# A change to a kernel

A Trainium2 kernel in raw Bass for eight cores. Each change is traced through the code before it is run; then its result is given, and at the end why.

## The inputs

From the reference program:

~~~python
D_MODEL = 1024
BATCH = 16
SEQ = 2048
DEPTH = 1
CONV_WIDTH = D_MODEL
CONV_KERNEL = 31
GLA_HEADS = 4
GLA_KEY_DIM = D_MODEL // 2
GLA_VAL_DIM = D_MODEL
GLA_DK = GLA_KEY_DIM // GLA_HEADS
GLA_DV = GLA_VAL_DIM // GLA_HEADS
GATE_RANK = 16
GATE_TEMP = 16.0
CHUNK = 64
EPS = 1e-6
IN_SIZES = (CONV_WIDTH, CONV_WIDTH, CONV_WIDTH,
            GLA_KEY_DIM, GLA_KEY_DIM, GLA_VAL_DIM, GATE_RANK, GLA_VAL_DIM,
            D_MODEL, D_MODEL)
IN_SPLITS = tuple(int(s) for s in np.cumsum(IN_SIZES)[:-1])
IN_WIDTH = int(sum(IN_SIZES))
kernel_name = "hybrid_conformer_conv_gla_gated_merge"
def setup_inputs(seed: int = 0) -> dict:
    key = jax.random.key(seed)
    ks = jax.random.split(key, 16)
    f32 = jnp.float32
    nrm = lambda k, shape, scale: jax.random.normal(k, shape, f32) * scale
    L = DEPTH
    return {
        "x": jax.random.normal(ks[0], (BATCH, SEQ, D_MODEL), f32),
        "norm_g": 1.0 + nrm(ks[1], (L, D_MODEL), 0.02),
        "w_in": nrm(ks[2], (L, D_MODEL, IN_WIDTH), D_MODEL ** -0.5),
        "conv_w": nrm(ks[3], (L, CONV_KERNEL, CONV_WIDTH), CONV_KERNEL ** -0.5),
        "conv_b": nrm(ks[4], (L, CONV_WIDTH), 0.02),
        "conv_ln_g": 1.0 + nrm(ks[5], (L, CONV_WIDTH), 0.02),
        "conv_ln_b": nrm(ks[6], (L, CONV_WIDTH), 0.02),
        "w_conv_out": nrm(ks[7], (L, CONV_WIDTH, D_MODEL), CONV_WIDTH ** -0.5),
        "gate_w2": nrm(ks[8], (L, GATE_RANK, GLA_KEY_DIM), GATE_RANK ** -0.5),
        "gate_b": nrm(ks[9], (L, GLA_KEY_DIM), 0.1),
        "gla_norm_g": 1.0 + nrm(ks[10], (L, GLA_DV), 0.02),
        "w_gla_out": nrm(ks[11], (L, GLA_VAL_DIM, D_MODEL), GLA_VAL_DIM ** -0.5),
        "w_out": nrm(ks[12], (L, D_MODEL, D_MODEL), D_MODEL ** -0.5),
        "final_g": 1.0 + nrm(ks[13], (D_MODEL,), 0.02),
    }
~~~

## The kernel

This version passes the check below. Parts that the changes do not touch are left out, as marked.

~~~python
import numpy as np
from contextlib import ExitStack
import concourse.bass as bass
import concourse.mybir as mybir
from concourse.bass_utils import run_bass_kernel_spmd
F32 = mybir.dt.float32
BF16 = mybir.dt.bfloat16
AF = mybir.ActivationFunctionType
ALU = mybir.AluOpType
D = 1024
SEQ = 2048
NCORE = 8
# ... lines 13 to 17 left out
KTAPS = 31
U_CG = lambda c: 2 * c
U_CV = lambda c: 2 * c + 1
# ... lines 21 to 28 left out
U_WCO = lambda c: 64 + G_ORDER.index(("co", c))
U_MG = lambda c: 64 + G_ORDER.index(("mg", c))
U_WGO = lambda c: 64 + G_ORDER.index(("go", c))
U_WO = lambda half: 88 + 4 * half
# ... lines 33 to 46 left out
class Weights:
    def __init__(self, n_tiles):
# ... lines 49 to 54 left out
        self.stage, self.stage_use, self.engine, self.cast = {}, {}, {}, {}
# ... lines 56 to 59 left out
        for g in range(n):
            sl = self.slot[g]
            self.prev[g] = last.get(sl)
            self.stores_before[g] = stored.get(sl)
# ... lines 64 to 71 left out
            elif not self.built[g]:
                way = (sl, self.fresh[g])
                landed[way] = landed.get(way, 0) + 1
# ... lines 75 to 79 left out
class Queue:
# ... lines 81 to 83 left out
    def wait_ge(self, sem, value):
        if value > self.passed.get(sem.name, 0):
            self.e.wait_ge(sem, value)
            self.passed[sem.name] = value
def nth(t, per, i):
    return t * per + i + 1
# ... lines 90 to 93 left out
def conv_bank(c):
    return (1, 2, 3, 0)[c % 4]
# ... lines 96 to 103 left out
def build_nc(n_tiles=NT):
# ... lines 105 to 107 left out
    pp_d = nc.dram_tensor("pp", [128, 56], F32, kind="ExternalInput").ap()
# ... lines 109 to 113 left out
    with ExitStack() as es:
        def sb(name, shape, dt):
            return es.enter_context(nc.sbuf_tensor("sb_" + name, shape, dt))
        def ps(name, shape, dt):
            return es.enter_context(nc.psum_tensor("ps_" + name, shape, dt))
        def sem(name):
            return es.enter_context(nc.semaphore(name))
        wglr = sb("wglr", [128, 256], BF16)
        identb = sb("identb", [128, 128], BF16)
        maskb = sb("maskb", [128, 128], BF16)
        onesb = sb("onesb", [128, 128], BF16)
        scanm = sb("scanm", [128, 512], BF16)
        Gn = sb("Gn", [128, D], F32)
        Gf = sb("Gf", [128, D], F32)
        pp = sb("pp", [128, 56], F32)
        gw2 = sb("gw2", [128, 512], BF16)
        glr = sb("glr", [128, 512], BF16)
        wn = sb("wn", [128, NB, 1024], BF16)
        wf = sb("wf", [128, NS, 1024], F32)
# ... lines 133 to 141 stand in the diff
        atm = big[:, 10752:11776].rearrange("p (c t) -> p c t", c=2)
        kts = big[:, 11776:13824].rearrange("p (h s t) -> p h s t", h=4, s=4)
        U1 = sb("U1", [128, 8, T], F32)
        sgr = sb("sgr", [128, 4, D], BF16)
        vT = sb("vT", [128, 4, D], BF16)
        yb = sb("yb", [128, 8, T], BF16)
        qs = sb("qs", [128, 4, T], BF16)
        ks = sb("ks", [128, 4, T], BF16)
        Tst = sb("Tst", [128, 4, 256], F32)
        Rbf = sb("Rbf", [128, 2, 4, 256], BF16)
        ssx = sb("ssx", [128, 16], F32)
        sso = sb("sso", [128, 4, 4], F32)
        tail = sb("tail", [128, 4], F32)
        gar = sb("gar", [128, 4, 4], F32)
        FP = sb("FP", [128, 10, 512], F32)
        HL = sb("HL", [128, 2, 512], BF16)
        sel = sb("sel", [128, 2, 128], BF16)
        junk = sb("junk", [128, 256], BF16)
        pb = [ps("pb%d" % i, [128, 512], F32) for i in range(6)]
        pb6 = ps("pb6", [128, 1024], BF16)
        pb = pb + [pb6, ps("pb7", [128, 512], F32)]
        y4 = yb[:].rearrange("p (s a) t -> p s (a t)", s=4)
        HP = sgr[:].rearrange("p s (a t) -> p (s a) t", a=2)
        fsq = qs[:].rearrange("p (k a) t -> p k (a t)", k=2)
# ... lines 166 to 173 stand in the diff
        def halves(ap):
            return ap.rearrange("p (q n) -> p q n", q=2)
        W = Weights(n_tiles)
        def by_half(ap, k):
            return ap.rearrange("p (h k m) -> p h k m", h=4, k=2)[:, :, k, :]
        def slot(g):
            return wn[:, W.slot[g], :]
        MU, RS = 8, 9
        x4 = FP[:, 0:4, :].rearrange("p a t -> p (a t)")
        f4 = FP[:, 4:8, :].rearrange("p a t -> p (a t)")
# ... lines 184 to 193 left out
        p_xt, p_gi, p_gz, p_cg, p_cv, p_v = [sem("p_" + n) for n in ("xt", "gi", "gz", "cg", "cv", "v")]
        p_cm, p_st, p_fs, p_qk, p_gr = [sem("p_" + n) for n in ("cm", "st", "fs", "qk", "gr")]
        p_sc, p_kt, p_o, p_kv, p_ot = [sem("p_" + n) for n in ("sc", "kt", "o", "kv", "ot")]
        p_cz, p_mc, p_wco, p_mg, p_wgo, p_wo = [sem("p_" + n) for n in ("cz", "mc", "wco", "mg", "wgo", "wo")]
        a_sqx, a_xt, a_gi, a_gz, a_ln, a_th = [sem("a_" + n) for n in ("sqx", "xt", "gi", "gz", "ln", "th")]
        a_ex, a_v, a_cu, a_cs, a_rs, a_si = [sem("a_" + n) for n in ("ex", "v", "cu", "cs", "rs", "si")]
        a_gr, a_kt, a_sqo, a_ot, a_cz, a_mc = [sem("a_" + n) for n in ("gr", "kt", "sqo", "ot", "cz", "mc")]
        a_mg, a_sqf, a_wc, a_hi = [sem("a_" + n) for n in ("mg", "sqf", "wc", "hi")]
# ... lines 202 to 208 stand in the diff
        c_id, c_cst, c_pp, c_gn, c_gf = [sem("c_" + n) for n in ("id", "cst", "pp", "gn", "gf")]
        s_wn = [sem("wn%d" % i) for i in range(NB)]
        s_wq = [sem("wq%d" % i) for i in range(NB)]
        s_wf = [sem("wf%d" % i) for i in range(NS)]
        s_ws = [sem("ws%d" % i) for i in range(NSTORE)]
        s_x0 = [sem("x0%d" % i) for i in range(2)]
# ... lines 215 to 221 stand in the diff
                return (p_cv if uid % 2 else p_cg), nth(t, 8, uid // 2)
            if uid < 20:
                return p_v, nth(t, 8, 3)
            if uid < 28:
                return p_cm, nth(t, 8, uid - 20)
# ... lines 227 to 236 left out
            if uid < 88:
                for c in range(8):
                    for of, done in ((U_WCO, p_wco), (U_MG, p_mg), (U_WGO, p_wgo)):
                        if of(c) == uid:
                            return done, nth(t, 8, c)
            return p_wo, nth(t, 8, 4 * ((uid - 88) // 4) + 3)
        def wait_h(q, t):
            q.wait_ge(a_xt, nth(t, 4, 3))
# ... lines 245 to 247 left out
            return s_ws[k % NSTORE], 16 * (k // NSTORE + 1)
        def cast_done(g):
            return (a_wc if W.engine[g] == "A" else d_wc), W.cast[g]
        def tensor_program(e):
            q = Queue(e)
# ... lines 253 to 262 stand in the diff
                    q.wait_ge(*cast_done(g))
                elif W.built[g]:
                    q.wait_ge(d_bc, uid - U_CONV(0) + 1)
                else:
                    q.wait_ge((s_wq if W.fresh[g] else s_wn)[W.slot[g]], 16 * W.land[g])
                return slot(g)
            def project(t, uid, src, done, b):
                wap = weights(t, uid)
                for kc in range(8):
                    i = e.matmul(pb[b][:], lhsT=wap[:, kc * 128:(kc + 1) * 128], rhs=src[:, kc, :],
                                 start=(kc == 0), stop=(kc == 7))
                i.then_inc(done, 1)
# ... lines 275 to 280 stand in the diff
                q.wait_ge(d_hb, j + 1)
                open_bank(6, a_xt, j + 1)
                for c in range(8):
                    i = e.transpose(out=pb6[:, c * 128:(c + 1) * 128], in_=hb[:, s % 2, c * 128:(c + 1) * 128],
                                    identity=identb[:])
                i.then_inc(p_xt, 1)
            def gate_in(t):
# ... lines 288 to 290 left out
                open_bank(b, a_gi, t + 1)
                for kc in range(8):
                    p = kc % 4
                    i = e.matmul(pb[b][32 * p:32 * p + 32, :], lhsT=wglr[:, kc * 32:kc * 32 + 32],
                                 rhs=hT[:, t % 2, kc, :], start=(kc < 4), stop=(kc >= 4), tile_position=(0, 32 * p))
                i.then_inc(p_gi, 1)
            def gate_z(t):
                q.wait_ge(g_cst, 6)
                q.wait_ge(a_gi, t + 1)
                for h in range(4):
                    b = next_bank()
                    open_bank(b, a_gz, nth(t, 4, h))
                    e.matmul(pb[b][:], lhsT=gw2[:, h * 128:(h + 1) * 128], rhs=glr[:],
                             start=True, stop=True).then_inc(p_gz, 1)
# ... lines 305 to 314 stand in the diff
                    i = e.matmul(pb[b][:], lhsT=hT[:, t % 2, kc, s * 128:(s + 1) * 128],
                                 rhs=wap[:, (kc % 2) * 512:(kc % 2) * 512 + 512], start=(kc == 0), stop=(kc == 7))
                i.then_inc(done, 1)
            def values(t, half):
                for s in range(4):
# ... lines 320 to 322 left out
                    if half == 0 or s % 2 == 0:
                        open_bank(b, d_v, nth(t, 6, s if half == 0 else 4 + s // 2))
                    else:
                        open_bank(b, a_v, nth(t, 2, s // 2))
                    wide(t, U_V(half), s, p_v, b)
# ... lines 328 to 341 stand in the diff
                q.wait_ge(g_cst, 4)
                if p == 0:
                    open_bank(4, d_lo, t + 1)
                q.wait_ge(d_cc, nth(t, 8, 2 * p + 1))
                q.wait_ge(a_cs, nth(t, 8, 2 * p + 1))
                for k in range(4):
                    i = e.matmul(pb[4][32 * k:32 * k + 32, :], lhsT=onesb[:, 0:32], rhs=HP[:, 4 * (p % 2) + k, :],
                                 start=(p == 0), stop=(p == 3), tile_position=(0, 32 * k))
                i.then_inc(p_st, 1)
            def conv_means(t):
                q.wait_ge(g_sel, 5)
                for k, b, at in ((0, 5, 0), (1, 7, 2)):
                    open_bank(b, d_rs, nth(t, 3, at))
                    q.wait_ge(d_lo, t + 1)
                    i = e.matmul(pb[b][:], lhsT=sel[:, k, :], rhs=HL[:, 1, :], start=True, stop=True)
                i.then_inc(p_fs, 1)
            def scores(t, s):
                cs = slice(s * 128, (s + 1) * 128)
                q.wait_ge(d_qk, nth(t, 8, 7))
                open_bank(4, d_at, nth(t, 4, s))
                for h in range(4):
                    i = e.matmul(pb[4][:, h * 128:(h + 1) * 128], lhsT=ks[:, h, cs], rhs=qs[:, h, cs],
                                 start=True, stop=True)
                i.then_inc(p_sc, 1)
                open_bank(6, a_kt, nth(t, 4, s))
# ... lines 367 to 369 left out
            def attend(t, s):
# ... lines 371 to 375 left out
                open_bank(0, d_on, nth(t, 4, s))
                open_bank(1, d_on, nth(t, 4, s))
                for h in range(4):
                    o = pb[h // 2][:, (h % 2) * 256:(h % 2) * 256 + 256]
# ... lines 380 to 385 left out
                open_bank(2, d_T, nth(t, 16, 4 * s + 1))
                open_bank(3, d_T, nth(t, 16, 4 * s + 3))
                for h in range(4):
                    e.matmul(pb[2 + h // 2][:, (h % 2) * 256:(h % 2) * 256 + 256],
                             lhsT=kts[:, h, s, :], rhs=vT[:, s, h * 256:(h + 1) * 256],
                             start=True, stop=True).then_inc(p_kv, 1)
            def o_transposes(t, s):
                q.wait_ge(d_on, nth(t, 4, s))
                open_bank(6, a_ot, nth(t, 4, s))
# ... lines 395 to 398 left out
            def filler(t, i):
                b = next_bank()
                if i < 8:
                    open_bank(b, a_cz, nth(t, 8, i))
                    project_h(t, U_CZ(i), p_cz, b)
                else:
                    open_bank(b, a_mc, nth(t, 8, i - 8))
                    project_h(t, U_MC(i - 8), p_mc, b)
            def conv_out(t, c):
                b = next_bank()
                open_bank(b, d_wco, nth(t, 8, c))
                wap = weights(t, U_WCO(c))
                for kc in range(8):
                    q.wait_ge(d_cz, nth(t, 8, kc))
                    i = e.matmul(pb[b][:], lhsT=wap[:, kc * 128:(kc + 1) * 128], rhs=aconv[:, kc, :],
                                 start=(kc == 0), stop=(kc == 7))
                i.then_inc(p_wco, 1)
            def merge_gate(t, c):
                b = next_bank()
                open_bank(b, a_mg, nth(t, 8, c))
                project_h(t, U_MG(c), p_mg, b)
            def gla_out(t, c):
                b = next_bank()
                wait_agla(q, t)
                open_bank(b, d_wgo, nth(t, 8, c))
                project(t, U_WGO(c), agla, p_wgo, b)
            def out_part(t, half, s, b, k0, k1):
                for kc in range(k0, k1):
                    wap = weights(t, U_WO(half) + kc // 2)
                    q.wait_ge(g_yb, nth(t, 8, kc))
                    i = e.matmul(pb[b][:], lhsT=yb[:, kc, s * 128:(s + 1) * 128],
                                 rhs=wap[:, (kc % 2) * 512:(kc % 2) * 512 + 512], start=(kc == 0), stop=(kc == 7))
                if k1 == 8:
                    i.then_inc(p_wo, 1)
            def out_all(t, half, s):
                b = next_bank()
                open_bank(b, d_add, nth(t, 8, 4 * half + s))
# ... lines 436 to 438 left out
            for t in range(n_tiles):
# ... lines 440 to 450 left out
                for h in range(8):
                    b = conv_bank(h)
                    open_bank(b, d_qk, nth(t, 8, h))
                    project_h(t, U_Q(h) if h < 4 else U_K(h - 4), p_qk, b)
# ... lines 455 to 458 left out
                for i in range(8):
                    b = conv_bank(i)
                    if i == 7:
                        scores(t, 0)
                    open_bank(b, a_gr, nth(t, 8, i))
# ... lines 464 to 492 left out
                for s in range(2):
                    open_bank(b01[s], d_add, nth(t, 8, s))
# ... lines 495 to 503 left out
        def scalar_program(e):
# ... lines 505 to 508 left out
            def casts(t, uid):
                while turn_cast["next"] < len(W.staged) and W.staged[turn_cast["next"]] <= t * N_U + uid + LEAD:
# ... lines 511 to 519 left out
                    q.wait_ge(c_pp, 16)
                    for k in range(2):
                        i = e.activation(out=by_half(slot(g), k), in_=by_half(wf[:, W.stage[g], :], k), func=AF.Copy,
                                         scale=pp[:, 24 + k:25 + k])
# ... lines 524 to 532 left out
            def x_evict(t, s):
                q.wait_ge(p_xt, nth(t, 4, s))
                e.activation(out=hT[:, t % 2, :, s * 128:(s + 1) * 128],
                             in_=pb6[:].rearrange("p (c t) -> p c t", c=8), func=AF.Copy).then_inc(a_xt, 1)
            def gate_in(t):
                b = next_bank()
                q.wait_ge(p_gi, t + 1)
                e.activation(out=glr[:], in_=pb[b][:], func=AF.Copy).then_inc(a_gi, 1)
            def gate_z(t):
                q.wait_ge(c_pp, 16)
# ... lines 543 to 545 left out
                for h in range(4):
                    b = next_bank()
                    q.wait_ge(p_gz, nth(t, 4, h))
                    e.activation(out=FP[:, 4 + h, :], in_=pb[b][:], func=AF.Exp, scale=-1.0,
                                 bias=pp[:, 32 + h:33 + h]).then_inc(a_gz, 1)
                q.wait_ge(a_gz, nth(t, 4, 3))
                e.activation(out=f4, in_=f4, func=AF.Ln, bias=1.0).then_inc(a_ln, 1)
# ... lines 553 to 560 left out
            def filler(t, i):
                b = next_bank()
                if i < 8:
                    q.wait_ge(p_cz, nth(t, 8, i))
                    e.activation(out=halves(aconv[:, i, :]), in_=phases(pb[b][:]), func=AF.Silu).then_inc(a_cz, 1)
                else:
                    q.wait_ge(p_mc, nth(t, 8, i - 8))
                    e.activation(out=yb[:, i - 8, :], in_=pb[b][:], func=AF.Tanh, scale=0.5).then_inc(a_mc, 1)
            def o_evict(t, s):
                q.wait_ge(p_ot, nth(t, 4, s))
                e.activation(out=agla[:, :, s * 128:(s + 1) * 128], in_=pb6[:].rearrange("p (c t) -> p c t", c=8),
                             func=AF.Copy).then_inc(a_ot, 1)
            def conv_evict(t, c):
                b = conv_bank(c)
# ... lines 575 to 584 stand in the diff
                    q.wait_ge(p_st, nth(t, 4, c // 2 - 2))
                elif t > 0:
                    q.wait_ge(d_on, nth(t - 1, 4, 3))
                else:
                    q.wait_ge(d_bc, 8)
                    q.wait_ge(g_cst, 7)
                e.activation(out=HP[:, 4 * (c // 2 % 2) + 2 * (c % 2) + 1, :], in_=U1[:, c, :],
                             func=AF.Square).then_inc(a_cs, 1)
            def v_evict(t, s):
                q.wait_ge(p_v, nth(t, 8, 4 + s))
                e.activation(out=vT[:, s, 512:1024], in_=pb[value_bank(4 + s)][:], func=AF.Copy).then_inc(a_v, 1)
            def ln_silu(t, c):
                casts(t, U_Q(0) + c + (3 if c >= 4 else 0))
                q.wait_ge(d_lm, nth(t, 8, c))
                e.activation(out=U1[:, c, :], in_=U1[:, c, :], func=AF.Silu, scale=pp[:, 8 + c:9 + c],
                             bias=pp[:, 16 + c:17 + c]).then_inc(a_si, 1)
            def gate_r(t, i):
# ... lines 602 to 604 left out
                e.activation(out=sgr[:, i % 4, i // 4 * 512:i // 4 * 512 + 512], in_=pb[conv_bank(i)][:],
# ... lines 606 to 610 left out
            def o_squares(t, s):
                for h in range(4):
                    q.wait_ge(p_o, nth(t, 16, 4 * s + h // 2 * 2 + 1))
                    q.wait_ge(a_sqo, 16 * t + 4 * s + h)
                    e.activation(out=junk[:], in_=pb[h // 2][:, (h % 2) * 256:(h % 2) * 256 + 256],
# ... lines 616 to 621 left out
            for t in range(n_tiles):
                more = t + 1 < n_tiles
                for c in range(8):
                    casts(t, U_CG(c))
                    b = next_bank()
                    next_bank()
                    q.wait_ge(p_cg, nth(t, 8, c))
                    if c >= 2:
                        q.wait_ge(d_u, nth(t, 8, c - 2))
# ... lines 631 to 635 left out
                    e.activation(out=FP[:, 8 + c % 2, :], in_=pb[b][:], func=AF.Tanh, scale=0.5).then_inc(a_th, 1)
# ... lines 637 to 641 left out
                q.wait_ge(d_sub, nth(t, 4, 3))
                q.wait_ge(d_gar, nth(t, 3, 2))
                e.activation(out=f4, in_=x4, func=AF.Exp, scale=1.0 / 16.0)
                e.activation(out=x4, in_=x4, func=AF.Exp, scale=-1.0 / 16.0).then_inc(a_ex, 1)
                e.activation(out=gar[:], in_=gar[:], func=AF.Exp, scale=-1.0 / 16.0).then_inc(a_ex, 1)
                for s in range(4):
                    casts(t, U_V(0) + s)
                for c in range(8):
                    casts(t, U_CONV(c))
                    conv_evict(t, c)
                casts(t, U_V(1))
                conv_square(t, 0)
                conv_square(t, 1)
                casts(t, U_V(1) + 1)
                conv_square(t, 2)
                conv_square(t, 3)
                v_evict(t, 1)
                casts(t, U_V(1) + 2)
                conv_square(t, 4)
# ... lines 661 to 666 left out
                e.activation(out=HL[:, 0, :], in_=pb[4][:], func=AF.Copy, scale=pp[:, 36:37]).then_inc(a_hi, 1)
                q.wait_ge(d_rs, nth(t, 3, 2))
                e.activation(out=FP[:, RS, :], in_=FP[:, RS, :], func=AF.Ln, bias=pp[:, 30:31]).then_inc(a_rs, 1)
                q.wait_ge(a_rs, nth(t, 2, 0))
                e.activation(out=FP[:, RS, :], in_=FP[:, RS, :], func=AF.Exp, scale=-0.5).then_inc(a_rs, 1)
# ... lines 672 to 697 left out
                for c in range(8):
# ... lines 699 to 706 left out
                    e.activation(out=FP[:, c % 4, :], in_=pb[b][:], func=AF.Tanh, scale=0.5).then_inc(a_mg, 1)
# ... lines 708 to 731 left out
        def vector_program(e):
# ... lines 733 to 735 left out
            def constants():
                q.wait_ge(c_id, 16)
                e.tensor_copy(out=identb[:], in_=FP[:, 8, 0:128]).then_inc(d_cst, 1)
                q.wait_ge(c_pp, 16)
                e.tensor_scalar(out=pp[:, 32:36], in0=pp[:, 32:36], scalar1=-1.0, scalar2=0.0,
                                op0=ALU.mult, op1=ALU.add).then_inc(d_cst, 1)
            turn_cast = {"next": 0}
            def casts(t, uid):
                while turn_cast["next"] < len(W.staged) and W.staged[turn_cast["next"]] <= t * N_U + uid + LEAD:
# ... lines 745 to 753 left out
                    q.wait_ge(c_pp, 16)
                    for k in range(2):
                        i = e.tensor_scalar(out=by_half(slot(g), k), in0=by_half(wf[:, W.stage[g], :], k),
                                            scalar1=pp[:, 24 + k:25 + k], scalar2=1.0, op0=ALU.mult, op1=ALU.mult)
                    i.then_inc(d_wc, 1)
            def conv_weights(c):
# ... lines 760 to 764 left out
                e.tensor_tensor(out=slot(g).rearrange("p (k m q) -> p k m q", k=32, q=2),
                                in0=taps[:, c, :, :].unsqueeze(2).to_broadcast([128, 32, 16, 2]),
                                in1=delta.unsqueeze(1).unsqueeze(3).to_broadcast([128, 32, 16, 2]),
                                op=ALU.mult).then_inc(d_bc, 1)
            def x_norm(t, s):
# ... lines 770 to 774 left out
                e.scalar_tensor_tensor(out=hb[:, s % 2, :], in0=xin(t, s), scalar=ssx[:, col:col + 1],
                                       in1=Gn[:], op0=ALU.mult, op1=ALU.mult).then_inc(d_hb, 1)
            def glu(t, c):
                next_bank()
                b = next_bank()
                j = 8 * t + c
                q.wait_ge(a_th, j + 1)
                q.wait_ge(p_cv, j + 1)
# ... lines 783 to 791 stand in the diff
                e.tensor_tensor_scan(out=FP[:, 4 + h, :], data0=scanm[:], data1=FP[:, 4 + h, :], initial=0.0,
                                     op0=ALU.mult, op1=ALU.add).then_inc(d_sc, 1)
            def decay_sub(t, h):
                a = slice(4 * h, 4 * h + 4)
                q.wait_ge(d_sc, nth(t, 4, h))
# ... lines 797 to 800 left out
            def chunk_decays(t):
# ... lines 802 to 807 left out
                e.tensor_tensor(out=gar[:, :, 1:4], in0=ref[:, :, 1:4], in1=tl[:, :, 0:3],
                                op=ALU.add).then_inc(d_gar, 1)
                q.wait_ge(g_ms, 2 * (t // TPS + 1))
                e.tensor_tensor(out=gar[:, :, 0:1], in0=ref[:, :, 0:1], in1=tail[:].unsqueeze(2),
                                op=ALU.add).then_inc(d_gar, 1)
                q.wait_ge(d_gar, nth(t, 3, 1))
                e.tensor_copy(out=tail[:].unsqueeze(2), in_=tl[:, :, 3:4]).then_inc(d_gar, 1)
            def v_evict(t, half, s):
# ... lines 816 to 821 stand in the diff
                    q.wait_ge(p_st, nth(t, 4, c // 2 - 2))
                elif t > 0:
                    q.wait_ge(a_gr, nth(t - 1, 8, 7))
                else:
                    q.wait_ge(g_cst, 7)
                e.tensor_copy(out=HP[:, 4 * (c // 2 % 2) + 2 * (c % 2), :], in_=U1[:, c, :]).then_inc(d_cc, 1)
            def sums_rest(t):
# ... lines 829 to 831 left out
                e.tensor_tensor(out=HL[:, 1, :], in0=pb[4][:], in1=HL[:, 0, :], op=ALU.subtract).then_inc(d_lo, 1)
            def conv_stats(t):
                q.wait_ge(p_fs, t + 1)
                e.tensor_copy(out=FP[:, MU, :], in_=pb[5][:]).then_inc(d_rs, 1)
                q.wait_ge(d_rs, nth(t, 3, 0))
                e.tensor_tensor(out=FP[:, RS, :], in0=FP[:, MU, :], in1=FP[:, MU, :], op=ALU.mult).then_inc(d_rs, 1)
                q.wait_ge(d_rs, nth(t, 3, 1))
                e.tensor_tensor(out=FP[:, RS, :], in0=pb[7][:], in1=FP[:, RS, :], op=ALU.subtract).then_inc(d_rs, 1)
            def ln_scale(t, c):
                q.wait_ge(g_ln, nth(t, 8, c))
                q.wait_ge(a_rs, nth(t, 2, 1))
                e.tensor_tensor(out=U1[:, c, :], in0=U1[:, c, :], in1=FP[:, RS, :], op=ALU.mult).then_inc(d_lm, 1)
            def qk(t, h):
                b = conv_bank(h)
# ... lines 846 to 849 left out
                if h < 4:
                    e.scalar_tensor_tensor(out=qs[:, h, :], in0=pb[b][:], scalar=float(128 ** -0.5), in1=FP[:, h, :],
                                           op0=ALU.mult, op1=ALU.mult).then_inc(d_qk, 1)
                else:
                    e.tensor_tensor(out=ks[:, h - 4, :], in0=pb[b][:], in1=FP[:, h, :],
                                    op=ALU.mult).then_inc(d_qk, 1)
            def conv_gate(t, i):
                q.wait_ge(a_si, nth(t, 8, i))
                q.wait_ge(a_cz, nth(t, 8, i))
                e.tensor_tensor(out=aconv[:, i, :], in0=U1[:, i, :], in1=aconv[:, i, :],
                                op=ALU.mult).then_inc(d_cz, 1)
            def mask(t, s):
# ... lines 862 to 865 left out
                e.tensor_tensor(out=atm[:, s % 2, :].rearrange("p (h t) -> p h t", h=4),
                                in0=pb[4][:].rearrange("p (h t) -> p h t", h=4),
                                in1=maskb[:].unsqueeze(1).to_broadcast([128, 4, 128]),
                                op=ALU.mult).then_inc(d_at, 1)
            def state(t, s):
                q.wait_ge(a_ex, nth(t, 2, 1))
                for h in range(4):
# ... lines 873 to 876 left out
                    e.scalar_tensor_tensor(out=Tst[:, h, :], in0=Tst[:, h, :], scalar=gar[:, h, s:s + 1],
                                           in1=pb[2 + h // 2][:, (h % 2) * 256:(h % 2) * 256 + 256],
                                           op0=ALU.mult, op1=ALU.add).then_inc(d_T, 1)
            def o_norm(t, s):
# ... lines 881 to 884 left out
                for h in range(4):
                    i = e.scalar_tensor_tensor(out=on[:, s % 2, h * 256:(h + 1) * 256],
                                               in0=pb[h // 2][:, (h % 2) * 256:(h % 2) * 256 + 256],
                                               scalar=sso[:, s, h:h + 1], in1=sgr[:, s, h * 256:(h + 1) * 256],
                                               op0=ALU.mult, op1=ALU.mult)
                i.then_inc(d_on, 1)
            def conv_out(t, c):
# ... lines 892 to 899 left out
                e.scalar_tensor_tensor(out=phases(FP[:, 4 + c % 4, :]), in0=phases(yb[:, c, :]), scalar=1.0,
                                       in1=halves(pb[b][:]), op0=ALU.add, op1=ALU.mult).then_inc(d_wco, 1)
            def gla_out(t, c):
# ... lines 903 to 905 left out
                e.scalar_tensor_tensor(out=FP[:, c % 4, :], in0=FP[:, c % 4, :], scalar=1.0, in1=pb[b][:],
                                       op0=ALU.add, op1=ALU.mult).then_inc(d_wgo, 1)
            def add(t, half, s, b):
                q.wait_ge(s_xr[s], 16 * (t + 1))
                q.wait_ge(p_wo, nth(t, 8, 4 * half + s))
                e.scalar_tensor_tensor(out=U1[:, 2 * s + half, :], in0=pb[b][:], scalar=0.5,
                                       in1=U1[:, 2 * s + half, :], op0=ALU.mult, op1=ALU.add).then_inc(d_add, 1)
            def fin(t, s):
# ... lines 914 to 916 left out
                e.scalar_tensor_tensor(out=u1v(s), in0=u1v(s), scalar=ssx[:, col:col + 1], in1=Gf[:],
                                       op0=ALU.mult, op1=ALU.mult).then_inc(d_fin, 1)
# ... lines 919 to 922 left out
            for t in range(n_tiles):
                more = t + 1 < n_tiles
                if t > 0:
                    fin(t - 1, 2)
                for c in range(8):
                    casts(t, U_CG(c))
# ... lines 929 to 932 left out
                    if t > 0 and c == 0:
                        fin(t - 1, 3)
# ... lines 935 to 945 left out
                for s in range(4):
                    casts(t, U_V(0) + s)
                    if t == 0:
                        conv_weights(2 * s)
                    v_evict(t, 0, s)
                    if t == 0:
# ... lines 952 to 957 stand in the diff
                    conv_cast(t, 2 * s + 1)
                    if s % 2 == 0:
                        v_evict(t, 1, s)
                for h in range(8):
                    casts(t, U_Q(0) + h)
# ... lines 963 to 999 left out
                for s in range(2):
                    casts(t, U_WO(0) + 2 * s)
                    add(t, 0, s, next_bank())
# ... lines 1003 to 1005 left out
                for s in (2, 3):
                    casts(t, U_WO(0) + s)
                    add(t, 0, s, next_bank())
                for s in range(4):
                    casts(t, U_WO(1) + s)
                    add(t, 1, s, next_bank())
                    if s >= 2:
                        fin(t, s - 2)
                if not more:
                    fin(t, 2)
                    fin(t, 3)
        def pool_program(e):
# ... lines 1018 to 1040 left out
                    e.memset(sel[32 * k:32 * k + 32, k % 2, :], 1.0 / (16 * D)).then_inc(g_sel, 1)
            def sequence_start(t):
                if t > 0:
                    q.wait_ge(d_T, 16 * t)
                    q.wait_ge(d_gar, 3 * t)
                e.memset(Tst[:], 0.0).then_inc(g_ms, 1)
# ... lines 1047 to 1054 stand in the diff
                    q.wait_ge(d_u, 8 * t)
                    e.tensor_copy(out=uh[:, :, 0:15], in_=uh[:, :, 256:271]).then_inc(g_hs, 1)
            def small_weights():
                q.wait_ge(c_cst, 16)
                e.tensor_copy(out=wglr[:], in_=cst[:, 256:512]).then_inc(g_cst, 1)
                e.tensor_copy(out=gw2[:], in_=cst[:, 512:1024]).then_inc(g_cst, 1)
                e.tensor_copy(out=maskb[:], in_=cst[:, 128:256]).then_inc(g_cst, 1)
            def rsqrt_x(t, s):
                col = (4 * t + s) % 8
                q.wait_ge(c_pp, 16)
                q.wait_ge(a_sqx, nth(t, 4, s))
                e.tensor_scalar(out=ssx[:, col:col + 1], in0=ssx[:, col:col + 1], scalar1=1.0 / D, scalar2=EPS,
                                op0=ALU.mult, op1=ALU.add).then_inc(g_x0, 1)
                q.wait_ge(g_x0, nth(t, 4, s))
                e.tensor_tensor(out=ssx[:, col:col + 1], in0=ssx[:, col:col + 1], in1=pp[:, 26:27],
                                op=ALU.pow).then_inc(g_rx, 1)
            def state_bf16(t, s):
                j = 4 * t + s
                for h in range(4):
# ... lines 1074 to 1080 left out
                    e.tensor_scalar(out=Rbf[:, j % 2, h, :], in0=Tst[:, h, :], scalar1=gar[:, h, s:s + 1],
                                    scalar2=1.0, op0=ALU.mult, op1=ALU.mult).then_inc(g_rbf, 1)
            def rsqrt_o(t, s):
                q.wait_ge(a_sqo, nth(t, 16, 4 * s + 3))
                e.tensor_scalar(out=sso[:, s, :], in0=sso[:, s, :], scalar1=1.0 / 256, scalar2=EPS,
                                op0=ALU.mult, op1=ALU.add).then_inc(g_s0, 1)
                q.wait_ge(g_s0, nth(t, 4, s))
                e.tensor_tensor(out=sso[:, s, :], in0=sso[:, s, :], in1=pp[:, 26:30],
                                op=ALU.pow).then_inc(g_rso, 1)
            def merge(t, c):
                q.wait_ge(d_wco, nth(t, 8, c))
                q.wait_ge(d_wgo, nth(t, 8, c))
                e.tensor_tensor(out=yb[:, c, :], in0=FP[:, 4 + c % 4, :], in1=FP[:, c % 4, :],
                                op=ALU.add).then_inc(g_yb, 1)
            def rsqrt_f(t, s):
                col = 8 + (t * 4 + s) % 8
                q.wait_ge(a_sqf, nth(t, 4, s))
                e.tensor_scalar(out=ssx[:, col:col + 1], in0=ssx[:, col:col + 1], scalar1=1.0 / D, scalar2=EPS,
                                op0=ALU.mult, op1=ALU.add).then_inc(g_f0, 1)
                q.wait_ge(g_f0, nth(t, 4, s))
                e.tensor_tensor(out=ssx[:, col:col + 1], in0=ssx[:, col:col + 1], in1=pp[:, 26:27],
# ... lines 1102 to 1113 left out
            for t in range(n_tiles):
# ... lines 1115 to 1118 left out
                for c in range(8):
                    fetch(t, U_CV(c))
                fetch(t, U_Q(0) + 1)
                q.wait_ge(d_rs, nth(t, 3, 0))
                for c in range(8):
# ... lines 1124 to 1128 left out
                    e.tensor_tensor(out=U1[:, c, :], in0=U1[:, c, :], in1=FP[:, MU, :],
# ... lines 1130 to 1154 left out
        def sync_program(e):
# ... lines 1156 to 1182 left out
            def store_weights(at):
                while stored[0] < min(at + 2, EARLY):
                    g = stored[0]
                    stored[0] += 1
                    if W.keep[g]:
                        if W.built[g]:
                            q.wait_ge(d_bc, g - U_CONV(0) + 1)
# ... lines 1190 to 1196 left out
                        e.dma_start(out=w_b[g % N_U], in_=slot(g)).then_inc(s_ws[k % NSTORE], 16)
            def load_x(t, s):
                j = 4 * t + s
                r0 = t * T + s * 128
                if t > 0:
                    q.wait_ge(d_hb, j - 1)
# ... lines 1203 to 1218 stand in the diff
                    e.dma_start(out=U1[:, 2 * k:2 * k + 2, 256 * g:256 * g + 256],
                                in_=stg[g::2, k % 2, :, :, :].rearrange("p r c n -> p (r c) n")).then_inc(s_rm[k], 16)
            def load_residual(t, s):
                r0 = t * T + s * 128
                q.wait_ge(d_cz, nth(t, 8, 2 * s + 1))
                e.dma_start(out=u1v(s), in_=x_d[r0:r0 + 128, :]).then_inc(s_xr[s], 16)
            def store(t, s):
                r0 = t * T + s * 128
                q.wait_ge(d_fin, nth(t, 4, s))
                e.dma_start(out=out_d[r0:r0 + 128, :], in_=u1v(s)).then_inc(s_out[s], 16)
            load_x(0, 0)
            e.dma_start(out=FP[:, 8, 0:128], in_=cst_d[:, 0:128]).then_inc(c_id, 16)
            e.dma_start(out=pp[:], in_=pp_d).then_inc(c_pp, 16)
# ... lines 1232 to 1239 left out
            for t in range(n_tiles):
                more = t + 1 < n_tiles
                for c in range(8):
                    load_weights(t, U_CV(c))
                    if t > 0 and c == 0:
                        store(t - 1, 0)
                        store(t - 1, 1)
# ... lines 1247 to 1256 stand in the diff
                    regroup(t, k)
                    load_weights(t, U_CONV(2 * k + 2) - 1)
                for uid in range(U_V(1), U_CZ(0)):
                    load_weights(t, uid)
                for s in range(4):
# ... lines 1262 to 1285 left out
            block.gpsimd(pool_program)
            block.sync(sync_program)
    return nc
def _unit(W, col0, ncols, width):
    blk = np.zeros((1024, width), np.float32)
# ... lines 1291 to 1298 stand in the diff
    by_m = _conv_rows().reshape(128)
    for c in range(8):
        w[U_CG(c)] = _unit(w_in[:, o_cgate + c * 128 + by_m], 0, 128, 128)
        w[U_CV(c)] = _unit(w_in[:, o_cval + c * 128 + by_m], 0, 128, 128)
        w[U_CZ(c)] = _unit(w_in, o_cz + c * 128, 128, 128)
# ... lines 1304 to 1311 left out
        for uid, W, o in ((U_V(half), w_in, o_v), (U_GR(half), w_in, o_gr), (U_WO(half), w_out, 0)):
            w[uid:uid + 4] = _unit(W, o + 512 * half, 512, 512).reshape(128, 4, 1024).transpose(1, 0, 2)
    return w
def _const_tables():
    j = np.arange(128)[:, None]
    i = np.arange(128)[None, :]
    ident = (j == i).astype(np.float32)
    le = (j <= i).astype(np.float32)
    return np.concatenate([ident, le], axis=1).astype(np.float32)
def _prep_inputs(x, norm_g, w_in, conv_w, conv_b, conv_ln_g, conv_ln_b, w_conv_out,
                 gate_w2, gate_b, gla_norm_g, w_gla_out, w_out, final_g):
    f = lambda a: np.ascontiguousarray(np.asarray(a, dtype=np.float32))
    x = f(x)
    w = _pack_weights(f(w_in)[0], f(w_conv_out)[0], f(w_gla_out)[0], f(w_out)[0])
    pp = np.zeros((128, 56), np.float32)
    rows = np.arange(128)
    for c in range(8):
        for r in range(2):
            pp[:, 40 + 2 * c + r] = f(conv_b)[0][c * 128 + 2 * (rows // 2) + r]
    pp[:, 8:16] = f(conv_ln_g)[0].reshape(8, 128).T
    pp[:, 16:24] = f(conv_ln_b)[0].reshape(8, 128).T
    pp[:, 24:26] = f(gla_norm_g)[0].reshape(2, 128).T
    pp[:, 26:30] = -0.5
    pp[:, 30] = EPS
    pp[:, 36] = rows % 32 >= 16
    pp[:, 32:36] = f(gate_b)[0].reshape(4, 128).T
# ... lines 1338 to 1353 stand in the diff
    }
    xs = x.reshape(NCORE, TOK_CORE, D)
    return [dict(shared, x=np.ascontiguousarray(xs[c])) for c in range(NCORE)]
def kernel(x, norm_g, w_in, conv_w, conv_b, conv_ln_g, conv_ln_b, w_conv_out,
           gate_w2, gate_b, gla_norm_g, w_gla_out, w_out, final_g):
    in_maps = _prep_inputs(x, norm_g, w_in, conv_w, conv_b, conv_ln_g, conv_ln_b, w_conv_out,
# ... lines 1360 to 1362 left out
    out = np.stack([np.asarray(r["out"], dtype=np.float32) for r in res.results], axis=0)
    return out.reshape(16, SEQ, D)
~~~

## The check

Each version is built for the chip and then run in the instruction-level simulator with its race detector on. The run must end, and the outputs must be finite and agree with the reference within bounds. A version can fail by a data race, a semaphore race, a deadlock, NaN or inf, wrong values, a read of memory that it has not written, or a refusal by the build. The simulator fills memory that was never written with NaN and refuses most reads of bytes that still belong to an earlier tile. The race detector takes semaphore waits and drains, with what follows from them, as order. Queue order serves between TensorE's matmuls and transposes, except in the row-tile case below; on another engine it does not order a compute instruction's write after an earlier compute instruction's read, whatever the distance. It also counts as data races, when nothing orders them, two engines on one PSUM bank and 32-partition quadrant, reads included; two matmuls from different row tiles of one tiling mode into one bank and quadrant; and two Pool instructions in which different Q7 cores both read or both write the same 16 partitions, the cores being counted from each operand's start partition. A wait on an engine's compute instruction covers its earlier compute instructions. Most reads of SBUF or PSUM bytes last written under another tensor's name are refused, padding included.

## Change 1, to the kernel above

~~~diff
--- before.py
+++ after.py
@@ -133,9 +133,9 @@
         xa = sb("xa", [128, 2, D], F32)
         hb = sb("hb", [128, 2, D], BF16)
         hT = sb("hT", [128, 2, 8, T], BF16)
-        u = sb("u", [128, 4, 2, 2, 272], BF16)
+        u = sb("u", [128, 8, 2, 272], BF16)
         big = sb("big", [128, 8 * 4 * 544], BF16)
-        u8 = big[:].rearrange("p (k m n) -> p k m n", k=4, m=8)
+        u4 = big[:].rearrange("p (c m n) -> p c m n", c=8, m=4)
         aconv = big[:, 0:4096].rearrange("p (c t) -> p c t", c=8)
         agla = big[:, 4352:8448].rearrange("p (c t) -> p c t", c=8)
         on = big[:, 8704:10752].rearrange("p (c t) -> p c t", c=2)
@@ -166,8 +166,8 @@
         cst = sgr[:].rearrange("p s t -> p (s t)").bitcast(F32)
         taps = cst[:, 1024:1536].rearrange("p (c k q) -> p c k q", c=8, q=2)
         delta = cst[:, 1536:1552]
-        uh = u[:].rearrange("p k q c n -> p (k q c) n")
-        ur = u[:].rearrange("p k q c n -> p k q (c n)")
+        uh = u[:].rearrange("p c h n -> p (c h) n")
+        ur = u[:].rearrange("p c h n -> p c (h n)")
         stg = xa[:].rearrange("p s (r c n) -> p s r c n", r=2, c=2)
         def phases(ap):
             return ap.rearrange("p (n q) -> p q n", q=2)
@@ -202,7 +202,7 @@
         d_cst, d_hb, d_sc, d_sub, d_gar, d_u = [sem("d_" + n) for n in ("cst", "hb", "sc", "sub", "gar", "u")]
         d_v, d_cc, d_rs, d_lm, d_qk, d_at = [sem("d_" + n) for n in ("v", "cc", "rs", "lm", "qk", "at")]
         d_T, d_on, d_cz, d_wco, d_wgo, d_add = [sem("d_" + n) for n in ("T", "on", "cz", "wco", "wgo", "add")]
-        d_fin, d_wc, d_bc, d_lo = [sem("d_" + n) for n in ("fin", "wc", "bc", "lo")]
+        d_fin, d_wc, d_bc, d_lo, d_cu = [sem("d_" + n) for n in ("fin", "wc", "bc", "lo", "cu")]
         g_x0, g_rx, g_ms, g_hs, g_ln = [sem("g_" + n) for n in ("x0", "rx", "ms", "hs", "ln")]
         g_rbf, g_s0, g_rso, g_yb, g_f0, g_rf = [sem("g_" + n) for n in ("rbf", "s0", "rso", "yb", "f0", "rf")]
         g_cst, g_sel = sem("g_cst"), sem("g_sel")
@@ -215,7 +215,7 @@
         s_xa = [sem("xa%d" % i) for i in range(2)]
         s_xr = [sem("xr%d" % i) for i in range(4)]
         s_out = [sem("o%d" % i) for i in range(4)]
-        s_u8 = [sem("u8s%d" % i) for i in range(4)]
+        s_u4 = [sem("u4s%d" % i) for i in range(8)]
         s_rm = [sem("rm%d" % i) for i in range(4)]
         def unit_done(t, uid):
             if uid < 16:
@@ -253,10 +253,10 @@
             bank_free = {}
             turn = Turn()
             next_bank = turn.next
-            def open_bank(b, sem, value):
-                if b in bank_free:
-                    q.wait_ge(*bank_free[b])
-                bank_free[b] = (sem, value)
+            def open_bank(b, sem, value, *also):
+                for pair in bank_free.get(b, ()):
+                    q.wait_ge(*pair)
+                bank_free[b] = ((sem, value),) + also
             def weights(t, uid):
                 g = t * N_U + uid
                 if g in W.stage:
@@ -275,6 +275,17 @@
             def project_h(t, uid, done, b):
                 wait_h(q, t)
                 project(t, uid, hT[:, t % 2], done, b)
+            def project_phases(t, uid, done, b):
+                wait_h(q, t)
+                wap = weights(t, uid)
+                for r in range(2):
+                    for kc in range(8):
+                        k = kc * 128 + r * 64
+                        for f in range(2):
+                            i = e.matmul(pb[b][64 * f:64 * f + 64, 256 * r:256 * r + 256], lhsT=wap[:, k:k + 64],
+                                         rhs=phases(hT[:, t % 2, kc, :])[:, f, :], start=(kc == 0), stop=(kc == 7),
+                                         tile_position=(0, 64 * f))
+                i.then_inc(done, 1)
             def x_transposes(t, s):
                 j = 4 * t + s
                 q.wait_ge(d_cst, 1)
@@ -305,10 +316,10 @@
             def glu(t, c):
                 b = next_bank()
                 open_bank(b, a_th, nth(t, 8, c))
-                project_h(t, U_CG(c), p_cg, b)
+                project_phases(t, U_CG(c), p_cg, b)
                 b = next_bank()
                 open_bank(b, d_u, nth(t, 8, c))
-                project_h(t, U_CV(c), p_cv, b)
+                project_phases(t, U_CV(c), p_cv, b)
             def wide(t, uid, s, done, b):
                 for kc in range(8):
                     wap = weights(t, uid + kc // 2)
@@ -328,14 +339,14 @@
             def conv(t, c):
                 b = conv_bank(c)
                 wap = weights(t, U_CONV(c))
-                q.wait_ge(s_u8[c // 2], 128 * (t + 1))
-                open_bank(b, a_cu, nth(t, 8, c))
+                q.wait_ge(s_u4[c], 64 * (t + 1))
+                open_bank(b, a_cu, nth(t, 8, c), (d_cu, nth(t, 8, c)))
                 for r in range(2):
                     for j in range(4):
                         for g in range(4):
                             k = (4 * r + g) * 128 + j * 32
                             i = e.matmul(pb[b][32 * g:32 * g + 32, 256 * r:256 * r + 256], lhsT=wap[:, k:k + 32],
-                                         rhs=u8[:, c // 2, 4 * r + g, 272 * (c % 2) + 4 * j:272 * (c % 2) + 4 * j + 256], start=(j == 0), stop=(j == 3),
+                                         rhs=u4[:, c, g, 272 * r + 4 * j:272 * r + 4 * j + 256], start=(j == 0), stop=(j == 3),
                                          tile_position=(0, 32 * g))
                 i.then_inc(p_cm, 1)
             def conv_sums(t, p):
@@ -575,10 +586,8 @@
                 q.wait_ge(p_cm, nth(t, 8, c))
                 if c >= 4:
                     q.wait_ge(s_rm[c // 2 - 2], 32 * (t + 1))
-                for r in range(2):
-                    i = e.activation(out=stg[:, c // 2 % 2, r, c % 2, :], in_=pb[b][:, 256 * r:256 * r + 256],
-                                     func=AF.Identity, scale=0.5, bias=pp[:, 40 + 2 * c + r:41 + 2 * c + r])
-                i.then_inc(a_cu, 1)
+                e.activation(out=stg[:, c // 2 % 2, 0, c % 2, :], in_=pb[b][:, 0:256], func=AF.Identity, scale=0.5,
+                             bias=pp[:, 40 + 2 * c:41 + 2 * c]).then_inc(a_cu, 1)
             def conv_square(t, c):
                 q.wait_ge(s_rm[c // 2], 32 * (t + 1))
                 if c >= 4:
@@ -783,9 +792,9 @@
                 q.wait_ge(g_hs, t + 1)
                 q.wait_ge(g_cst, 3)
                 if t > 0:
-                    q.wait_ge(s_u8[c // 2], 128 * t)
-                e.scalar_tensor_tensor(out=u[:, c // 2, :, c % 2, 15:271], in0=phases(FP[:, 8 + c % 2, :]), scalar=1.0,
-                                       in1=phases(pb[b][:]), op0=ALU.add, op1=ALU.mult).then_inc(d_u, 1)
+                    q.wait_ge(s_u4[c], 64 * t)
+                e.scalar_tensor_tensor(out=u[:, c, :, 15:271], in0=halves(FP[:, 8 + c % 2, :]), scalar=1.0,
+                                       in1=halves(pb[b][:]), op0=ALU.add, op1=ALU.mult).then_inc(d_u, 1)
             def decay_scan(t, h):
                 q.wait_ge(a_ln, t + 1)
                 q.wait_ge(g_cst, 2)
@@ -816,6 +825,14 @@
                 q.wait_ge(p_v, nth(t, 8, 4 * half + s))
                 e.tensor_copy(out=vT[:, s, half * 512:(half + 1) * 512],
                               in_=pb[value_bank(4 * half + s)][:]).then_inc(d_v, 1)
+            def conv_evict(t, c):
+                b = conv_bank(c)
+                q.wait_ge(p_cm, nth(t, 8, c))
+                q.wait_ge(c_pp, 16)
+                if c >= 4:
+                    q.wait_ge(s_rm[c // 2 - 2], 32 * (t + 1))
+                e.tensor_scalar(out=stg[:, c // 2 % 2, 1, c % 2, :], in0=pb[b][:, 256:512], scalar1=0.5,
+                                scalar2=pp[:, 41 + 2 * c:42 + 2 * c], op0=ALU.mult, op1=ALU.add).then_inc(d_cu, 1)
             def conv_cast(t, c):
                 q.wait_ge(s_rm[c // 2], 32 * (t + 1))
                 if c >= 4:
@@ -952,6 +969,7 @@
                         conv_weights(2 * s + 1)
                 for c in range(8):
                     casts(t, U_CONV(c))
+                    conv_evict(t, c)
                 for s in range(4):
                     casts(t, U_V(1) + s)
                     conv_cast(t, 2 * s)
@@ -1047,8 +1065,8 @@
                 e.memset(tail[:], 0.0).then_inc(g_ms, 1)
             def halo(t):
                 if t > 0:
-                    for k in range(4):
-                        q.wait_ge(s_u8[k], 128 * t)
+                    for c in range(8):
+                        q.wait_ge(s_u4[c], 64 * t)
                 if t % TPS == 0:
                     e.memset(uh[:, :, 0:15], 0.0).then_inc(g_hs, 1)
                 else:
@@ -1203,16 +1221,16 @@
                     for k in range(4):
                         q.wait_ge(s_rm[k], 32 * t)
                 e.dma_start(out=xin(t, s), in_=x_d[r0:r0 + 128, :]).then_inc(x_landed(t, s)[0], 16)
-            def shift(t, k):
+            def shift(t, c):
                 q.wait_ge(g_hs, t + 1)
-                q.wait_ge(d_u, nth(t, 8, 2 * k + 1))
+                q.wait_ge(d_u, nth(t, 8, c))
                 if t > 0:
                     q.wait_ge(p_wgo, nth(t - 1, 8, 7))
-                for g in (0, 4, 1, 5, 2, 6, 3, 7):
-                    e.dma_start(out=u8[g::8, k, :, 0:540],
-                                in_=ur[:, k, g % 2, g // 2:g // 2 + 540]).then_inc(s_u8[k], 16)
+                for g in range(4):
+                    e.dma_start(out=u4[g::4, c, :, 0:540], in_=ur[:, c, g:g + 540]).then_inc(s_u4[c], 16)
             def regroup(t, k):
                 q.wait_ge(a_cu, nth(t, 8, 2 * k + 1))
+                q.wait_ge(d_cu, nth(t, 8, 2 * k + 1))
                 if t > 0:
                     q.wait_ge(s_out[k], 16 * t)
                 for g in range(2):
@@ -1247,10 +1265,10 @@
                         store(t - 1, 2)
                     if t > 0 and c == 1:
                         store(t - 1, 3)
-                    if c in (2, 4, 6):
-                        shift(t, c // 2 - 1)
+                    if c > 0:
+                        shift(t, c - 1)
                 load_weights(t, U_V(0))
-                shift(t, 3)
+                shift(t, 7)
                 for uid in range(U_V(0), U_CONV(0)):
                     load_weights(t, uid)
                 for k in range(4):
@@ -1291,8 +1309,8 @@
     blk[:, :ncols] = W[:, col0:col0 + ncols]
     return blk.reshape(8, 128, width).transpose(1, 0, 2).reshape(128, 8 * width)
 def _conv_rows():
-    ch, b = np.arange(16)[:, None], np.arange(8)[None, :]
-    return 2 * (16 * (b % 4) + ch) + b // 4
+    r, ch, m = np.arange(2)[:, None, None], np.arange(16)[None, :, None], np.arange(4)[None, None, :]
+    return 2 * (16 * m + ch) + r
 def _pack_weights(w_in, w_conv_out, w_gla_out, w_out):
     w = np.zeros((N_U, 128, 1024), np.float32)
     o_cval, o_cgate, o_cz, o_q, o_k, o_v, o_glr, o_gr, o_mc, o_mg = 0, 1024, 2048, 3072, 3584, 4096, 5120, 5136, 6160, 7184
@@ -1338,16 +1356,17 @@
     gw2 = np.zeros((128, 512), np.float32)
     for q in range(4):
         gw2[32 * q:32 * q + 16] = f(gate_w2)[0]
-    taps = np.zeros((16, 8, 8, 8, 4, 2), np.float32)
+    taps = np.zeros((2, 16, 4, 8, 2, 4, 4, 2), np.float32)
     cw = f(conv_w)[0].reshape(KTAPS, 8, 128)[:, :, _conv_rows()]
-    for s in range(8):
-        for j in range(4):
-            for q in range(2):
-                k = 8 * j + s - q
-                if 0 <= k < KTAPS:
-                    taps[:, s, :, :, j, q] = cw[k].transpose(1, 0, 2)
+    for f0 in range(2):
+        for g in range(4):
+            for j in range(4):
+                for q in range(2):
+                    k = 8 * j + 2 * g + f0 - q
+                    if 0 <= k < KTAPS:
+                        taps[f0, :, g, :, :, :, j, q] = cw[k].transpose(2, 0, 1, 3)
     taps = taps.reshape(128, 512)
-    delta = np.repeat(np.eye(16, dtype=np.float32), 8, axis=0)
+    delta = np.tile(np.repeat(np.eye(16, dtype=np.float32), 4, axis=0), (2, 1))
     cst = np.concatenate([_const_tables(), _unit(f(w_in)[0], 5120, 16, 32), gw2, taps, delta], axis=1)
     shared = {
         "w": w, "pp": pp, "ng": f(norm_g)[0], "fg": f(final_g), "cst": cst,
~~~

### Trace

1. Hunks, in order.
- `u` becomes `[128, 8, 2, 272]`, and `big` is viewed as `u4` (c=8, m=4, n=544).
- `uh` and `ur` are re-viewed; `stg` is unchanged.
- Semaphore `d_cu` is added; four `s_u8` become eight `s_u4`.
- `open_bank` keeps several pairs per bank.
- `project_phases` is new (64-column tiles), and `glu` on TensorE uses it.
- `conv` waits `s_u4[c]`, opens its bank on `a_cu` and `d_cu`, and reads `u4`.
- ScalarE `conv_evict` now takes columns 0:256 only.
- VectorE `glu` writes `u[:, c, :, 15:271]` through `halves`.
- VectorE gets a `conv_evict` for columns 256:512, and its loop calls it.
- Pool `halo` waits eight `s_u4`.
- `shift` works per c with four DMAs; `regroup` adds a `d_cu` wait; the sync loop calls `shift` eight times.
- Host: `_conv_rows`, `taps` and `delta` change.

2. Sizes and views. Old `u` is 4*2*2*272 = 4352 elements and new `u` is 8*2*272 = 4352. `uh` is 16 rows of 272 in both, so halo columns 0:15 and pad column 271 stay at the same bytes. `u4` covers 8*4*544 = 17408 elements, all of `big`. No space grows. Five more semaphores are asked for; NB, NS and NSTORE are left out, so the total cannot be formed. The printed sets with known counts come to 109 of the 256 on the core, of which some are reserved.

3. `project_phases`. For r=0, kc=0 it writes partitions 0:64 and 64:128, columns 0:256; for r=1, columns 256:512. Does the `start` at r=1 destroy r=0? The Trainium skill's PSUM page says `first_mm` clears bits, not data, over the bank in the quadrants written. The r=0 sums are finished by then, so their data stay. The f=0 and f=1 groups that interleave lie in different quadrants. Both use row position 0 with K=128, so they are column tiles, not row tiles. Output starts 0 and 64 match `tile_position=(0, 64 * f)`. The moving operand is 256 columns with step 2. The increment is on the last matmul, which covers the earlier ones. Closed.

4. Channel layout. `_conv_rows` has shape (2,16,4) with value 2*(16m+ch)+r, so flattened column 64r+4ch+m selects that channel. The bank therefore holds at partition 64f+4ch+m, column 256r+n, that channel at time 2n+f. `halves` splits r from n for both FP and PSUM, and `u[:, c, r, 15+n]` receives it. The tanh is elementwise, so its layout agrees. Closed.

5. `shift`. Input `ur[:, c, g:g+540]` has 128*540 elements; output `u4[g::4, c, :, 0:540]` has 32*4*540, the same. In order, output partition 4i+g, block m takes input partition 4i+m, with i = 16f+ch. Hence u4[64f+4ch+g, c, m, x] = u[64f+4ch+m, c, x+g]. At g=3 the last index is 542, and pad 271 is read as the old `g // 2 = 3` read it. Whether a left-out Pool line writes that pad is not printed; its bytes are unmoved. `conv` reads up to 272+12+255 = 539, inside 540. For r=0 the highest index is 267, plus g=3 gives 270, so the pad never enters a sum. Closed on bounds.

6. Taps. Array axes are f0, ch, g, c, r, m, j, q. `cw[k].transpose(2, 0, 1, 3)` turns (c,r,ch,m) into (ch,c,r,m), which fits the assigned slice. The partition is 64f0+4ch+g; the tap index is (4r+m)*4+j, as in `k = (4 * r + g) * 128 + j * 32`. `delta` row 64f0+4ch+g is identity row ch. A u4 column 4j+n sits at time 2(4j+n+g-15)+f0, so with k = 8j+2g+f0-q the product is tap k at time (2n+q)+k-30. The largest useful k is 30. Output row 32m+2ch+q and the bias row `2 * (rows // 2) + r` agree. Does anything give a wrong value? No; the arithmetic closes.

7. Semaphore counts. Each c has four DMAs of 16, so 64 per tile, and the waits are `64 * (t + 1)` before reading and `64 * t` before overwriting `u` or the halo. `shift(t, c)` waits `d_u` nth(t,8,c), value 1 at t=0, c=0. At sync trip c=1 it needs glu 0; at c=7, glu 6; after the loop, glu 7. Each follows the `load_weights` call for that unit's CV. Closed.

8. Could the eviction deadlock? `regroup(t, 0)` wants `a_cu` >= 2 and `d_cu` >= 2 from c=0 and 1. Neither eviction waits for `s_rm` until c=4, which wants regroup 0; c=6 and 7 want regroup 1, after c=2 and 3. Bank 1 for c=4 reopens after both counts reach 1. No cycle appears. The VectorE operands are legal: a PSUM fp32 read, an immediate and one `[P,1]` fp32 scalar, with SBUF output. `c_pp` is waited for.

9. Are the two evictions ordered against each other? Take t=0, c=0, bank `conv_bank(0)` = 1. ScalarE runs `q.wait_ge(p_cm, nth(t, 8, c))`, value 1, then reads `in_=pb[b][:, 0:256]` on all 128 partitions. VectorE runs `q.wait_ge(p_cm, nth(t, 8, c))`, value 1, and `c_pp`, then reads `in0=pb[b][:, 256:512]` on all 128 partitions. The columns are disjoint, but 512 fp32 are one 2 KiB bank, and both touch all four quadrants of it.

10. Could another wait order them? ScalarE would need `d_cu` before its read, or VectorE `a_cu`. The printed functions have neither; those two meet only in `open_bank` and `regroup`, both after the reads. For c=4, bank 1 again, both wait `s_rm[0]`, which orders them after c=0 and 1 only. c=7, bank 0, waits `s_rm[1]`, which covers c=2 and 3. The `casts` bodies are partly left out, but they precede each eviction and could order it only after earlier work; ScalarE's eviction for c would have to finish before VectorE's, or the reverse, for every c.

11. What does that unordered pair mean? The Trainium skill's PSUM page states that the chip does not arbitrate: ScalarE and VectorE reading one bank and quadrant at once raise `PSUM_COLLISION`, even with disjoint columns, and reads come back wrong. The check counts reads of one bank and quadrant by two engines as a data race. The suspicion stands: p_cm releases both engines at once.

12. Remaining places. The `stg` halves written differ in the r axis, and `regroup` waits for both. TensorE's reuse of the bank waits for both. `u4` overwrites `big` behind `p_wgo` of tile t-1, as the printed `shift` shows. No other fault is found there.

13. Weighing. Layout, taps, counts and waits agree, and no refusal or cycle is visible. The split eviction puts ScalarE and VectorE on one PSUM bank and the same quadrants with only `p_cm` before each, from tile 0, c=0 on. The missing order does not depend on the schedule. Expected: a data race reported as a PSUM bank conflict between the two `conv_evict` reads.

Verdict before the run: it fails with a data race (chance of passing: 4 in 100).

### Result

The version failed with a data race.

~~~text
PsumBankConflict: PSUM bank conflict (core 0): DVE READ(ps_pb1) and the earlier Activation READ(ps_pb1) both use PSUM bank 1, partitions 0-31, and nothing orders them: the earlier instruction is Activation instruction #26 and engine DVE is only synchronized with Activation instructions through #22.
Prior Instruction I-14409 : ACT Activation out=[dt.float32@sb_xa_set:[[2048, 128], [1, 256]]] in=[dt.float32@ps_pb1_set:[[512, 128], [1, 256]], dt.float32@sb_pp_set+40:[[56, 128], [1, 1]], 0.5, 0] func=ActivationFunctionType.Identity  update:S[a_cu]++1
Current Instruction I-16451 : DVE TensorScalarPtr out=[dt.float32@sb_xa_set+512:[[2048, 128], [1, 256]]] in=[dt.float32@ps_pb1_set+256:[[512, 128], [1, 256]], 0.5, dt.float32@sb_pp_set+41:[[56, 128], [1, 1]]] op0=AluOpType.mult reverse0=False op1=AluOpType.add reverse1=False apply_transpose=False is_tensor_scalar_addr=False is_scalar_tensor_tensor=False is_tensor_tensor_scan=False negate_second_output=False  update:S[d_cu]++1
~~~

## Trying a fix

Steps 9 to 11 found it: Activation I-14409 reads `ps_pb1` columns 0:256, DVE I-16451 columns 256:512, after the same `p_cm`. DVE is synchronized through Activation #22, and the earlier read is #26. One eviction must wait for the other; VectorE waiting on `a_cu` supplies that for every c.

~~~diff
--- before.py
+++ after.py
@@ -829,4 +829,5 @@
                 b = conv_bank(c)
                 q.wait_ge(p_cm, nth(t, 8, c))
+                q.wait_ge(a_cu, nth(t, 8, c))
                 q.wait_ge(c_pp, 16)
                 if c >= 4:
~~~

`a_cu` gains one count per c, so nth(t, 8, c) puts each DVE read after the ScalarE read of that bank, and TensorE reopens the bank only after `d_cu`. ScalarE's eviction of c needs at most `s_rm` from earlier pairs, so the printed waits form no cycle. The left-out `casts` lines could still hide one, and the new projection, shift and host tables have not yet been proved by a full run. Chance of passing: 87 in 100.

The patched version passed the check.

The pass confirms that the one `a_cu` wait cures the conflict, here in the simulator and not on a chip. It gives up overlap of the two reads of one bank; both engines still evict. "One eviction must wait for the other" is too strong: whole banks per engine would also do. "needs at most `s_rm`" omits `p_cm`, which ScalarE's eviction also awaits. The retained projection, shift and tables passed only together.

## Why change 1 failed

The check's rule decides it: two engines on one PSUM bank and 32-partition quadrant need an order, reads included, whatever the columns. The Trainium skill's PSUM page treats the chip the same way: it measured ScalarE and VectorE reads of disjoint columns colliding, with mostly wrong data where they overlap in time. Before the change ScalarE alone read both halves, so its two reads were never a pair of engines.

The trace in hindsight. The forecast was right, and steps 9 to 11 decided it. The recounts hold: 109 printed semaphores, highest shift index 542, 64 counts per `s_u4`, bank 1 for c=0 and c=4. The patched version keeps the `project_phases`, shift and taps lines, so its pass settles for the simulator the doubts of steps 3 to 7. It also answers step 8 for the form with both engines on each bank: the run ended, with the added `a_cu` wait in place. Step 10 rested partly on the left-out `casts` bodies, and the message confirms that nothing there ordered the pair. The message's bias columns, `sb_pp_set+40` and `+41`, are those of c=0; it prints no tile number, and tile 0 is likely.

To carry over. When a change moves part of a PSUM eviction to a second engine, check whether both engines read the same bank and 32-partition quadrant after one shared wait; disjoint columns do not separate them. A wait of one engine on the other's count does, and so does splitting the work by whole banks or by 32-partition quadrants.
